# A change to a kernel

A Trainium2 kernel in raw Bass. Each change is traced through the code before it is run; then its result is given, and at the end why.

## The inputs

From the reference program:

~~~python
D_MODEL = 2048
BATCH = 1
SEQ = 256
DEPTH = 1
PLE_DIM = 256
MIX_WIDTH = D_MODEL
HG_KEY = 128
HG_VAL = 128
HG_WIDTH = MIX_WIDTH // 2
HG_HEADS = HG_WIDTH // HG_KEY
ATT_HEAD_DIM = 128
ATT_WIDTH = MIX_WIDTH - HG_WIDTH
ATT_HEADS = ATT_WIDTH // ATT_HEAD_DIM
DILATED_BRANCHES = ((128, 1), (512, 4), (2048, 16))
ATT_BLOCK = 128
CHUNK = 64
D_FF = 5632
CONV_WIDTH = 3
EPS = 1e-6
IN_SIZES = (HG_WIDTH, HG_WIDTH, HG_WIDTH, HG_WIDTH, ATT_WIDTH, ATT_WIDTH, ATT_WIDTH)
IN_COLS = sum(IN_SIZES)
MEM_LEN = 256
HEAD_DIM = 128
N_CONV_GROUPS = 4
CONV_W = N_CONV_GROUPS * HEAD_DIM
CONV_K = 31
N_FOX_HEADS = 8
FOX_W = N_FOX_HEADS * HEAD_DIM
N_MEM_HEADS = 4
MEM_W = N_MEM_HEADS * HEAD_DIM
MIX_W = CONV_W + FOX_W + MEM_W
Q_BLOCK = 128
FORGET_BIAS_INIT = 2.0
D_IN = 3 * CONV_W + 4 * FOX_W + N_FOX_HEADS + 2 * MEM_W
_drawn_inputs = setup_inputs
def setup_inputs(seed=0):
    out = dict(first_inputs(seed))
    for name, value in second_inputs(seed + 1).items():
        if name != "x":
            out[name + "_2"] = value
    return out
def setup_inputs(seed=0):
    import zlib
    import numpy as np
    out = dict(_drawn_inputs(seed))
    spreads = {}
    factors = {'conv_b': 3.489,
     'mem_2': 3.391,
     'norm_g_2': 4.972,
     'mem_norm_g_2': 8.0,
     'b_f_2': 64.0,
     'conv_b_2': 39.043,
     'conv_ln_g_2': 42.152,
     'conv_ln_b_2': 171.871,
     'w_mem_kv_2': 3.228}
    for name, (base, spread) in spreads.items():
        noise = np.random.default_rng([zlib.crc32(name.encode()), seed]).standard_normal(out[name].shape)
        drawn = base * np.exp(spread * noise) if base else spread * noise
        out[name] = __import__('jax').numpy.asarray(drawn.astype(out[name].dtype))
    for name, factor in factors.items():
        out[name] = (out[name] * factor).astype(out[name].dtype)
    return out
~~~

## The kernel

This version passes the check below. Parts that the changes do not touch are left out, as marked.

~~~python
from contextlib import ExitStack
import numpy as np
import concourse.bass as bass
from concourse import mybir
F32 = mybir.dt.float32
F32R = mybir.dt.float32r
BF16 = mybir.dt.bfloat16
U8 = mybir.dt.uint8
ALU = mybir.AluOpType
ACT = mybir.ActivationFunctionType
AX_X = mybir.AxisListType.X
P = 128
T = 256
D = 2048
KT = D // P
HEADS = 8
MEM_HEADS = 4
GROUPS = 4
TAPS = 31
FF = 5632
FT = FF // P
DOWN_CELLS = 11
BW = KT * P
NS = 4
# ... lines 25 to 28 left out
FOX_ROWS = 2 * PARTS * HEADS
QUARTERS = 4
# ... lines 31 to 34 left out
G_OUT, U_OUT = 61, 61
G_FILL, U_FILL = 77, 77
G_UP, U_UP = 80, 80
G_DOWN, U_DOWN = 168, 168
# ... lines 39 to 58 left out
class Chain:
    def __init__(self, eng, sem):
        self.eng, self.sem, self.base, self.j = eng, sem, 0, 0
    def link(self, ins):
        self.j += 1
        ins.then_inc(self.sem, 1)
        self.eng.wait_ge(self.sem, self.base + self.j)
    def enter(self, i, per):
        self.start, self.per = self.base + self.j, per
        self.base, self.j = self.start + i * per, 0
    def leave(self, n):
        assert self.j == self.per, f"{self.sem}: {self.j} steps in the loop's body, {self.per} stated"
        self.base, self.j = self.start + n * self.per, 0
def build(nc, a, out):
    with ExitStack() as ctx:
        def sem(name):
            return ctx.enter_context(nc.semaphore(name))
# ... lines 76 to 81 left out
        def over(name, region_at, offset, shape, dt=F32):
            return nc.alloc_sbuf_tensor_at(name, shape, dt, offset=region_at + offset)
        stage_at = at[0]
        stage = sb("stage", [P, NS, BW])
        wlo = over("wlo", stage_at, 0, [P, NS, BW], F32R)
        whi = sb("whi", [P, NS, BW], F32R)
# ... lines 88 to 96 left out
        mkv = sb("mkv", [P, HEADS, T])
        small = sb("small", [P, 2, T])
        tmp = sb("tmp", [P, 2, T])
        rstd = sb("rstd", [P, T])
        acc = sb("acc", [P, T])
        cols = sb("cols", [P, 32])
        dummy = sb("dummy", [P, 2])
        conv_at = at[0]
        lmask = sb("lmask", [P, LEVELS, 2 * P], U8)
        mult = sb("mult", [P, 3 * P], BF16)
        bias_att = sb("bias_att", [P, 3 * P], BF16)
        upb = over("upb", conv_at, 0, [P, 2, T + 2])
# ... lines 109 to 111 left out
        a_at = at[0]
        act_a = sb("act_a", [P, KT, 2 * T], F32R)
        big_at = at[0]
        big = sb("big", [P, FT, 2 * T], F32R)
        KB = 1024
# ... lines 117 to 151 left out
        eq = work0("eq", [P, T])
        eg = work0("eg", [P, T])
        on1 = work0("on1", [P, T])
        osq = work0("osq", [P, T])
        osb = work0("osb", [P, T])
        var = work0("var", [P, T])
        sm = work0("sm", [P, 3 * P])
        pT = work0("pT", [P, 3 * P])
# ... lines 160 to 166 stand in the diff
        xs_p = act_a[:, 8:10, :]
        xs_h = big[:, 0:KT, :]
        pe_out = over("pe_out", big_at, 32 * KB, [P, KT, T])
        pg_x = over("pg_x", big_at, 48 * KB, [P, 2, T])
        pg_s = over("pg_s", big_at, 50 * KB, [P, 2, T])
        xs_y = big[:, 0:KT, :]
        xs_cv = big[:, 40:44, :]
# ... lines 174 to 208 left out
        h4 = over("h4", a_at, 0, [P, KT, T])
        o_out = over("o_out", a_at, 16 * KB, [P, KT, T])
        assert at[0] <= nc.sbuf_top, at[0] - nc.sbuf_top
        ps = ctx.enter_context(nc.psum_tensor("ps", [P, 2, 2 * T], F32))
        ps_lev = ctx.enter_context(nc.psum_tensor("ps_lev", [P, 2, 2, T], F32))
        ps_sc = ctx.enter_context(nc.psum_tensor("ps_sc", [P, 2 * T], F32))
        ps_t = ctx.enter_context(nc.psum_tensor("ps_t", [P, 2 * T], F32))
# ... lines 216 to 221 stand in the diff
        def s(name):
            if name not in S:
# ... lines 224 to 235 stand in the diff
        def event(name):
            kind, n = once[name]
            return s(kind), n
# ... lines 239 to 246 stand in the diff
        def step(name, n):
            kind, before = steps[name]
            return s(kind), n + before
        w_landed = [sem(f"w_landed{i}") for i in range(NS)]
        w_hi, w_lo, w_used = sem("w_hi"), sem("w_lo"), sem("w_used")
        part_made, small_ready, out_free = sem("part_made"), sem("small_ready"), sem("out_free")
        vector_step, scalar_step, pool_step = sem("vector_step"), sem("scalar_step"), sem("pool_step")
# ... lines 254 to 256 left out
        def output_made(eng, g, o, last, before):
            eng.wait_ge(*((w_used, g + 1) if o == last else (part_made, before + o + 1)))
# ... lines 259 to 261 left out
        def x_part(c):
            return slice(KT + c * KT * T // QUARTERS if c else 0, KT + (c + 1) * KT * T // QUARTERS)
# ... lines 264 to 268 left out
        def quarter(c):
            return slice(c * KT // QUARTERS, (c + 1) * KT // QUARTERS)
# ... lines 271 to 273 left out
        def _(sp):
            def load(g, source, slot):
                if not (isinstance(g, int) and g < NS):
                    sp.wait_ge(w_used, g - (NS - 1))
                width = source.shape[-1]
                sp.dma_start(stage[:, slot, 0:width], source).then_inc(w_landed[slot], 16)
            def load_run(start, count, source):
                n = count // NS
                with sp.Fori(0, n) as i:
                    for j in range(NS):
                        load(start + i * NS + j, source[i * NS + j], (start + j) % NS)
                for j in range(n * NS, count):
                    load(start + j, source[j], (start + j) % NS)
            def constant(dst, name, done="consts_in"):
                full = tuple(slice(None) for _ in dst.shape)
                sp.dma_start(dst[full], a[name]).then_inc(s(done), 16)
            for c in range(QUARTERS):
                part = cells_of(c)
# ... lines 292 to 295 left out
            sp.dma_start(vec[:, :], a["vec"]).then_inc(s("consts_in"), 16)
# ... lines 297 to 301 left out
            load(5, a["w_a"][5], 1)
            load(6, a["w_a"][6], 2)
            load(7, a["w_a"][7], 3)
            constant(mem_raw, "memT", "mem_in")
            load_run(2 * NS, G_OUT - 2 * NS, a["w_a"][2 * NS:G_OUT])
            load_run(G_OUT, NS, a["w_a"][G_OUT:G_OUT + NS])
# ... lines 308 to 320 stand in the diff
            load_run(G_DOWN + 4, G_PE - G_DOWN - 4, a["w_down"][4:])
            load_run(G_PE, G_CONV + 4 - G_PE, a["w_b"])
            sp.wait_ge(s("h3_ready"), KT)
            sp.dma_start(bias_fox, a["bias_fox"]).then_inc(s("fox_in"), 16)
            sp.dma_start(wfg[:, :, :], a["wfg"]).then_inc(s("fox_in"), 16)
            sp.dma_start(fox_rows[:, :], a["fox_rows"]).then_inc(s("fox_in"), 16)
            load_run(G_CONV + 4, N_BLOCKS - G_CONV - 4, a["w_b"][G_CONV + 4 - G_PE:])
            for c in range(QUARTERS):
                sp.wait_ge(*(s("o_ready"), c + 1) if c < QUARTERS - 1 else (s("o_last"), 1))
                sp.dma_start(out[:, quarter(c), :], o_out[:, quarter(c), :]).then_inc(s("out_done"), 16)
            sp.wait_ge(s("out_done"), QUARTERS * 16)
        @block.scalar
        def _(act):
            chain = Chain(act, scalar_step)
            link = chain.link
            def hi(start, i, per, j, cells=KT):
                slot = (start + j) % NS
                act.wait_ge(w_landed[slot], i * (16 * per // NS) + 16 * ((start + j) // NS + 1))
                act.activation(whi[:, slot, 0:cells * P], stage[:, slot, 0:cells * P], ACT.Copy).then_inc(w_hi, 1)
            def evac(u, b, ahead=0):
                act.wait_ge(w_used, u + ahead + 1)
                act.wait_ge(out_free, u + 1)
                act.activation(small[:, b, :], ps[:, b, T:2 * T], ACT.Copy).then_inc(small_ready, 1)
# ... lines 344 to 347 left out
            def norm(t, name):
                inverse_root(t, event(name + "_ms"), event(name + "_norm")[0])
            def split_hi(dst, src, done, scale=1.0):
                act.activation(dst, src, ACT.Copy, scale=scale).then_inc(step(done, 0)[0] if done in steps else s(done), 1)
            for c in range(QUARTERS):
                act.dma_start(x_in[:, x_part(c)], a["xT"][:, x_part(c)]).then_inc(s(f"x_in{c}"), 16)
            act.wait_ge(out_free, 2)
            act.activation(dummy[:, 1:2], dummy[:, 0:1], ACT.Copy).then_inc(small_ready, 2)
            for c in range(QUARTERS):
                act.wait_ge(s(f"x_in{c}"), 16)
                act.activation(squares[:, quarter(c), :], h[:, quarter(c), :], ACT.Square).then_inc(step("x_squared", 0)[0], 1)
# ... lines 359 to 491 left out
            recurrence_out(HEADS - 1)
            for j in range(4):
                evac(U_OUT + j, (j + 1) % 2)
                hi(G_OUT, 0, 0, j + 3)
            with act.Fori(0, 3) as i:
                for j in range(4):
# ... lines 498 to 521 stand in the diff
                w = [vec[:, bass.ds(V["conv"] + 4 * block + c, 1)] for c in (2, 3)]
                act.wait_ge(s("up_ready"), block + 1)
                act.activation(cy[:, b, :], upb[:, b, 2:T + 2], ACT.Identity, scale=w[0], bias=w[1])\
                   .then_inc(s("tap_made"), 1)
            def split_gated(pair):
                act.wait_ge(s("gv_done"), pair + 1)
                act.activation(big[:, bass.ds(pair, 1), 0:T], cy[:, 1:2, :], ACT.Copy).then_inc(s("xs_g_hi"), 1)
            def mlp_pairs(i, first=False, last=False):
# ... lines 530 to 545 stand in the diff
                        hi(G_UP, i, 4, 2 * q + 4, DOWN_CELLS if last else KT)
# ... lines 547 to 558 stand in the diff
                        act.wait_ge(w_used, G_DOWN + 8 * i + j + 1)
                        act.wait_ge(out_free, U_DOWN + 2 * i + j // 4 + 1)
                        act.activation(small[:, j // 4, :], ps[:, j // 4, T:2 * T], ACT.Copy).then_inc(small_ready, 1)
                    if last and j == 7:
                        act.activation(dummy[:, 1:2], ones[:, 0:1], ACT.Ln)
                    hi(G_DOWN, i, 8, j + 3, KT if last and j + 3 >= 8 else DOWN_CELLS)
            with act.Fori(0, KT // 2 - 1) as i:
# ... lines 566 to 570 left out
            def keep(outputs):
                for o in outputs:
                    output_made(act, G_PE + o // 8, o % 8, 7, o // 8 * 7)
                    act.activation(pe_out[:, o, :], whole_outputs[o % 4], ACT.Copy).then_inc(s("pe_kept"), 1)
            def split_h2(c):
                act.wait_ge(*step("h2_ready", c) if c else event("h2_first"))
                act.activation(xs_h[:, quarter(c), 0:T], h[:, quarter(c), :], ACT.Copy).then_inc(s("xs_h_hi"), 1)
# ... lines 578 to 734 left out
        def _(dve):
            chain = Chain(dve, vector_step)
            link = chain.link
            def lo(start, i, per, j, cells=KT):
                dve.wait_ge(w_hi, i * per + (start + j + 1))
                slot = (start + j) % NS
                part = slice(0, cells * P)
                dve.tensor_tensor(wlo[:, slot, part], stage[:, slot, part], whi[:, slot, part].bitcast(F32),
                                  ALU.subtract).then_inc(w_lo, 1)
            def add(u, b, dst=None):
                dve.wait_ge(small_ready, u + 1)
                dve.tensor_tensor(tmp[:, b, :] if dst is None else dst, ps[:, b, 0:T], small[:, b, :],
                                  ALU.add).then_inc(out_free, 1)
# ... lines 748 to 759 left out
            def mean_square(src, n, done):
                dve.tensor_scalar(n, src, 1.0 / D, EPS, ALU.mult, ALU.add).then_inc(event(done)[0], 1)
# ... lines 762 to 820 left out
            def place_levels(i, levels):
                for n in levels:
# ... lines 823 to 827 left out
                    if n == 0:
                        dst, made = diag, made.rearrange("p (c t) -> p c t", c=2)
                    else:
                        m = 2 ** (n - 1)
                        dst, mask = odd(diag, m), odd(mask, m)
# ... lines 833 to 983 left out
            with dve.Fori(0, 3) as i:
                for j in range(4):
                    add(U_OUT + 4 + 4 * i + j, (j + 1) % 2, dst=mixed[:, bass.ds(4 + 4 * i + j, 1), :].squeeze(1))
                    lo(G_OUT + 4, i, 4, j + 3)
            dve.wait_ge(*event("mixed_summed"))
            mean_square(ps_a, rstd[:, :], "mixed_ms")
            dve.wait_ge(*step("mixed_gain", KT))
            dve.wait_ge(*event("mixed_norm"))
# ... lines 992 to 997 stand in the diff
            def split_h1(c):
                for k in range(KT)[quarter(c)]:
                    dve.wait_ge(*step("xs_u_hi", k + 1))
# ... lines 1001 to 1023 stand in the diff
                dve.wait_ge(s("tap_made"), block + 1)
                link(dve.scalar_tensor_tensor(out=cy[:, b, :], in0=upb[:, b, 1:T + 1], scalar=w[1], in1=cy[:, b, :],
                                              op0=ALU.mult, op1=ALU.add))
                dve.scalar_tensor_tensor(out=cy[:, b, :], in0=upb[:, b, 0:T], scalar=w[0], in1=cy[:, b, :],
                                         op0=ALU.mult, op1=ALU.add).then_inc(s(done), 1)
            def gate(pair):
                conv(2 * pair + 1, 1, "val_conv")
                dve.wait_ge(s("gelu_done"), pair + 1)
                dve.wait_ge(s("val_conv"), pair + 1)
                dve.tensor_tensor(cy[:, 1, :], cy[:, 1, :], gl[:, :], ALU.mult).then_inc(s("gv_done"), 1)
            def split_gated(pair):
                dve.wait_ge(s("xs_g_hi"), pair + 1)
                dve.tensor_tensor(big[:, bass.ds(pair, 1), T:2 * T], cy[:, 1:2, :],
                                  big[:, bass.ds(pair, 1), 0:T].bitcast(F32), ALU.subtract).then_inc(s("xs_g"), 1)
            def mlp_pairs(i, first=False, last=False):
# ... lines 1039 to 1055 stand in the diff
                        add(u + 1, 1)
                        conv(2 * pair, 0, "gate_conv")
                        lo(G_UP, i, 4, 2 * q + 4, DOWN_CELLS if last else KT)
            mlp_pairs(0, first=True)
            with dve.Fori(0, FT // 2 - 2) as n:
                chain.enter(n, 4)
                mlp_pairs(n + 1)
                chain.leave(FT // 2 - 2)
# ... lines 1064 to 1069 stand in the diff
                        add(U_DOWN + 2 * i + j // 4, j // 4, dst=y[:, bass.ds(2 * i + j // 4, 1), :].squeeze(1))
                    if not (last and j >= 6):
                        lo(G_DOWN, i, 8, j + 3, KT if last and j + 3 >= 8 else DOWN_CELLS)
            with dve.Fori(0, KT // 2 - 1) as i:
                down_pair(i)
            for k in range(2):
                dve.wait_ge(s("xs_p_hi"), k + 1)
# ... lines 1077 to 1079 left out
            def split_h2(c):
                dve.wait_ge(s("xs_h_hi"), c + 1)
                dve.tensor_tensor(xs_h[:, quarter(c), T:2 * T], h[:, quarter(c), :],
                                  xs_h[:, quarter(c), 0:T].bitcast(F32), ALU.subtract).then_inc(s("xs_h"), 1)
            lo(G_PE, 0, 0, 1)
            dve.wait_ge(*event("y_summed"))
            mean_square(ps_a, rstd[:, :], "y_ms")
            lo(G_PE, 0, 0, 2)
            dve.wait_ge(*step("y_gain", KT))
            dve.wait_ge(*event("y_norm"))
# ... lines 1090 to 1232 left out
                    dve.tensor_scalar(mu[:, :], uc_square, 1.0 / (GROUPS * P), EPS, ALU.mult, ALU.add).then_inc(event("uc_ms")[0], 1)
# ... lines 1234 to 1306 left out
        def _(pool):
            chain = Chain(pool, pool_step)
            link = chain.link
            def halve(t, n, dst, done):
                while n > 2:
                    n //= 2
                    link(pool.tensor_tensor(t[:, 0:n, :], t[:, 0:n, :], t[:, n:2 * n, :], ALU.add))
                pool.tensor_tensor(dst, t[:, 0, :], t[:, 1, :], ALU.add).then_inc(event(done)[0], 1)
# ... lines 1315 to 1345 left out
            def squares_and_gain(count, tile, sq, ready, done, gain):
                link(pool.memset(acc[:, :], 0.0))
                total = acc[:, :].unsqueeze(1)
                with pool.Fori(0, count) as i:
                    chain.enter(i, 1)
                    ready(i)
                    link(pool.tensor_tensor(sq, tile(i), tile(i), ALU.mult))
                    pool.tensor_tensor(total, total, sq, ALU.add).then_inc(step(done + "_acc", 0)[0], 1)
                    if gain is not None:
                        g = column(gain, i).unsqueeze(2).to_broadcast([P, 1, T])
# ... lines 1356 to 1364 stand in the diff
                by_norm = rstd[:, :].unsqueeze(1).to_broadcast([P, KT // QUARTERS, T])
                last = quarter(QUARTERS - 1)
                pool.wait_ge(*step(name + "_gain", KT))
                link(pool.tensor_tensor(t[:, last, :], t[:, last, :], by_norm, ALU.mult))
                for c in range(1, QUARTERS):
# ... lines 1370 to 1396 stand in the diff
            residual(y, "y")
            squares_and_gain(KT, lambda i: h[:, bass.ds(i, 1), :], sq3.unsqueeze(1),
                             lambda i: pool.wait_ge(s("h3_ready"), i + 1), "h3", None)
            def add_tap(i, j):
                made = (sg_c, usq)[j % 2]
                for half in range(2):
                    pair = slice(2 * half, 2 * half + 2)
# ... lines 1404 to 1406 left out
                    pool.tensor_tensor(uc[:, pair, :], uc[:, pair, :], made[:, pair, :], ALU.add).then_inc(s("product_added"), 1)
# ... lines 1408 to 1414 left out
            pool.tensor_tensor(sg_c[:, 2, :], sg_c[:, 0, :], sg_c[:, 1, :], ALU.add).then_inc(event("uc_sum")[0], 1)
            pool.wait_ge(*event("usq_ready"))
            link(pool.tensor_tensor(usq[:, 0:2, :], usq[:, 0:2, :], usq[:, 2:4, :], ALU.add))
            pool.tensor_tensor(usq[:, 0, :], usq[:, 0, :], usq[:, 1, :], ALU.add).then_inc(event("usq_sum")[0], 1)
            pool.wait_ge(*event("h3_ms"))
# ... lines 1420 to 1422 left out
            link(pool.tensor_tensor(h4[:, KT - 1, :], h4[:, KT - 1, :],
                                    column("final_g", KT - 1).to_broadcast([P, T]), ALU.mult))
            pool.wait_ge(*step("h4_gain", KT - 1))
            pool.wait_ge(*event("h4_norm"))
            by_norm = rstd[:, :].unsqueeze(1).to_broadcast([P, KT // QUARTERS, T])
            last = quarter(QUARTERS - 1)
            pool.tensor_tensor(o_out[:, last, :], h4[:, last, :], by_norm, ALU.mult).then_inc(s("o_last"), 1)
# ... lines 1430 to 1437 stand in the diff
                    if ready is not None:
                        ready(c)
                    ins = product(slot, c, xs[:, c, :], bank, opens and n == 0, closes and n == len(order) - 1)
                return ins
            def await_block(start, i, per, j, u):
                pe.wait_ge(w_lo, i * per + (start + j + 1))
                pe.wait_ge(out_free, u + 1)
            def whole(start, i, per, j, u, bank, xs, order=tuple(range(KT)), ready=None):
                await_block(start, i, per, j, u)
                cells((start + j) % NS, bank, xs, order, ready=ready).then_inc(w_used, 1)
            def column_sums(dst, srcs, waits, done):
                for n, src in enumerate(srcs):
                    pe.wait_ge(*waits(n))
                    ins = pe.matmul(dst, ones[:, :], src, start=n == 0, stop=n == len(srcs) - 1)
                ins.then_inc(event(done)[0], 1)
            def turn(dst, src, done, inc=1):
                ins = pe.transpose(dst, src, ident[:, :])
                if inc:
                    ins.then_inc(s(done), 1)
            def masked_scores(q, k, terms):
                for t, (c0, c1) in enumerate(((0, P), (P, 3 * P))):
# ... lines 1459 to 1461 left out
                    ins = pe.matmul(ps_sc[:, c0:c1], q[:, rows], k[:, 0:n], start=not terms(rows, n), stop=True)
# ... lines 1463 to 1466 left out
            def recurrence_summed(n):
                wait(pe, "osq_ready", n + 1)
                wait(pe, "lev_used", (n + 1) * LEVELS)
                pe.matmul(ps_lev[:, 1, 0, :], ones[:, :], osq[:, :], start=True, stop=True).then_inc(s("o_summed"), 1)
# ... lines 1471 to 1478 left out
            def levels(i, which):
                for n in which:
# ... lines 1481 to 1485 left out
                    if n < LEVELS:
                        width = P if n == 0 else P // 2
                        for c in range(2):
                            tile = slice(c * P, c * P + P)
                            ins = pe.matmul(ps_lev[:, n // 2 % 2, n % 2, c * width:(c + 1) * width], keys[:, tile],
                                            queries[:, tile] if n == 0 else odd(queries[:, tile], 2 ** (n - 1)),
                                            start=True, stop=True)
                    else:
                        ins = pe.matmul(ps_cross, keys[:, 0:P], queries[:, P:T], start=True, stop=True)
# ... lines 1495 to 1524 left out
            def first_head():
# ... lines 1526 to 1529 left out
                for c in range(QUARTERS):
                    for g, dst in enumerate(first_outputs):
                        pe.wait_ge(*first_landed(g, c))
                        for k in range(KT)[quarter(c)]:
                            if g == 0:
                                pe.wait_ge(s("xg"), k + 1)
                            ins = pe.matmul(dst, stage[:, g, k * P:(k + 1) * P], xg[:, k, :], start=k == 0, stop=k == KT - 1)
# ... lines 1537 to 1539 left out
                cells(2, 0, act_a, range(KT),
                      ready=lambda c: pe.wait_ge(s("xs_x"), c * QUARTERS // KT + 1)).then_inc(w_used, 1)
# ... lines 1542 to 1605 left out
            await_block(G_OUT, 0, 0, 0, U_OUT)
# ... lines 1607 to 1609 left out
            await_block(G_OUT, 0, 0, 1, U_OUT + 1)
# ... lines 1611 to 1615 left out
            for j in range(2):
                cells((G_OUT + j) % NS, (j + 1) % 2, xs_mix, late, opens=False).then_inc(w_used, 1)
            for j in range(2, 4):
                whole(G_OUT, 0, 0, j, U_OUT + j, (j + 1) % 2, xs_mix)
            with pe.Fori(0, 3) as i:
                for j in range(4):
                    whole(G_OUT + 4, i, 4, j, U_OUT + 4 + 4 * i + j, (j + 1) % 2, xs_mix)
            await_block(G_FILL, 0, 0, 0, U_FILL)
# ... lines 1624 to 1642 stand in the diff
                    pe.wait_ge(w_lo, G_DOWN + 8 * i + j + 1)
                    if part == 0:
                        pe.wait_ge(out_free, U_DOWN + 2 * i + bank + 1)
                    if j < 4:
                        pe.wait_ge(s("xs_g"), DOWN_CELLS * (part + 1))
                    for c in range(DOWN_CELLS):
                        k = DOWN_CELLS * part + c
                        ins = product((G_DOWN + j) % NS, c, big[:, k, :], bank, k == 0, k == FT - 1)
                    ins.then_inc(w_used, 1)
            def parts(g, outs, last, per, xs, kept=None):
                pe.wait_ge(w_lo, g + 1)
                for o in outs:
# ... lines 1655 to 1657 left out
                    for c in range(per):
# ... lines 1659 to 1662 left out
                        ins = pe.matmul(place, wlo[:, g % NS, cell], x_hi, start=False, stop=c == per - 1)
                    ins.then_inc(w_used if o == last else part_made, 1)
# ... lines 1665 to 1669 left out
            for j in range(4):
                whole(G_PG, 0, 0, j, U_PG + j, j % 2, xs_h,
                      ready=None if j else lambda c: pe.wait_ge(s("xs_h"), c * QUARTERS // KT + 1))
# ... lines 1673 to 1676 left out
            for j in range(2):
                await_block(G_CONV, 0, 0, j, U_CONV + j)
                cells((G_CONV + j) % NS, j, act_a, range(late), closes=False,
                      ready=None if j else lambda c: pe.wait_ge(s("xs_n"), c + 1))
            for j in range(2):
                cells((G_CONV + j) % NS, j, act_a, range(late, KT), opens=False,
                      ready=None if j else lambda c: pe.wait_ge(s("xs_n"), c + 1)).then_inc(w_used, 1)
# ... lines 1684 to 1687 left out
            for k in range(KT):
                ins = pe.matmul(ps_t[0:FOX_ROWS, 0:T], wfg[:, k, :], h[:, k, :], start=k == 0, stop=k == KT - 1)
# ... lines 1690 to 1722 left out
                for t in range(2):
                    for m in range(2):
                        turn(ps_t[:, m * T + t * P:m * T + t * P + P], fs[:, t * T + m * P:t * T + m * P + P],
                             "mp_turned", t and m)
            def memory_out(n):
                pe.wait_ge(s("mvtok_ready"), n + 1)
                pe.wait_ge(s("mpT_ready"), n + 1)
# ... lines 1730 to 1736 stand in the diff
                memory_turned(n - 1) if n else fox_turned(HEADS - 1)
                whole(G_MEM, 0, 0, 2 * n + 1, u + 1, 1, act_a)
                memory_out(n - 1) if n else fox_out(HEADS - 1)
                pe.wait_ge(s("mq_ready"), n + 1)
                for t in range(2):
                    ins = pe.matmul(ps_sc[:, t * T:t * T + T], fqT[:, t * P:t * P + P], mkv[:, n, :], start=True, stop=True)
                ins.then_inc(s("msc_ready"), 1)
# ... lines 1744 to 1760 left out
            with pe.Fori(0, 4) as i:
                for j in range(4):
                    whole(G_OUT2, i, 4, j, U_OUT2 + 4 * i + j, j % 2, xs_y, order,
                          ready=None if j else lambda c: c == 0 and pe.wait_ge(s("xs_yc"), GROUPS))
            column_sums(ps_a, [acc[:, :], sq4[:, 1, :]],
                        lambda n: event("h4_last_sq") if n else step("h4_acc", KT - 1), "h4_summed")
def kernel(**inputs):
# ... lines 1768 to 1779 left out
    hq, hf, hi, hg, aq, ak, av = (blocks(w) for w in np.split(w_in, 7, axis=1))
    mkv = blocks(get["w_mem_kv_2"][0])
# ... lines 1782 to 1785 left out
    w_a = np.concatenate([mix, blocks(get["w_out"][0]), mkv[[0, 1, HEADS - 1]], up])
# ... lines 1787 to 1792 left out
    conv = np.stack([blocks(cv_a), blocks(cv_b)], axis=1).reshape(2 * GROUPS, P, BW)
    fox = np.stack([blocks(fq), blocks(fk), blocks(fv), blocks(fg)], axis=1).reshape(4 * HEADS, P, BW)
    mem = np.stack([blocks(mq), blocks(mg)], axis=1).reshape(2 * MEM_HEADS, P, BW)
# ... lines 1796 to 1802 left out
    for part in range(PARTS):
# ... lines 1804 to 1842 left out
~~~

## The check

Each version is built for the chip and then run in the instruction-level simulator with its race detector on. The run must end, and the outputs must be finite and agree with the reference within bounds. A version can fail by a data race, a semaphore race, a deadlock, NaN or inf, wrong values, a read of memory that it has not written, or a refusal by the build. The simulator fills memory that was never written with NaN and refuses most reads of bytes that still belong to an earlier tile.

## Change 1, to the kernel above

~~~diff
--- before.py
+++ after.py
@@ -160,7 +160,8 @@
         mixed = over("mixed", big_at, 64 * KB, [P, KT, T])
         sq1 = over("sq1", big_at, 80 * KB, [P, T])
         rstd_mem = over("rstd_mem", big_at, 86 * KB, [P, T])
-        mem_again = over("mem_again", a_at, 0, [P, KT, T])
+        mem_again = over("mem_again", big_at, 48 * KB, [P, KT, T])
+        first_up = over("first_up", big_at, 82 * KB, [P, 2, T])
         y = over("y", a_at, 0, [P, KT, T])
         p_raw = over("p_raw", a_at, 20 * KB, [P, 2, T])
         sq2 = over("sq2", a_at, 22 * KB, [P, T])
@@ -216,6 +217,7 @@
         bank_a = ctx.enter_context(nc.psum_tensor("bank_a", [P, 2 * T], F32))
         ps_a, ps_cross = bank_a[:, 0:T], bank_a[:, T:T + P]
         ps_b = ctx.enter_context(nc.psum_tensor("ps_b", [P, 2 * T], F32))[:, 0:T]
+        wide_banks = [ps_lev[:, b, :, :].rearrange("p a b -> p (a b)") for b in range(2)]
         first_outputs = [ps_lev[:, 0, 0, :], ps_lev[:, 1, 0, :]]
         whole_outputs = [ps_lev[:, 0, 0, :], ps_lev[:, 1, 0, :], ps_sc[:, 0:T], ps_t[:, 0:T]]
         S = {}
@@ -224,12 +226,12 @@
                 S[name] = sem(name)
             return S[name]
         once = {name: (kind, n + 1) for kind, names in (
-            ("summed", ("x_summed", "mixed_summed", "mem_summed", "h1_summed", "y_summed", "h3_summed", "uc_summed",
+            ("summed", ("x_summed", "mixed_summed", "h1_summed", "mem_summed", "y_summed", "h3_summed", "uc_summed",
                         "usq_summed", "h4_summed")),
-            ("mean_square", ("x_ms", "mixed_ms", "mem_ms", "h1_ms", "y_ms", "h3_ms", "uc_ms", "h4_ms")),
-            ("normed", ("x_norm", "mixed_norm", "mem_norm", "h1_norm", "y_norm", "h3_norm", "uc_norm", "h4_norm")),
-            ("squares_added", ("x_sum", "mem_sum", "h1_sum", "uc_sum", "usq_sum")),
-            ("first_added", ("h1_first", "h2_first")),
+            ("mean_square", ("x_ms", "mixed_ms", "h1_ms", "mem_ms", "y_ms", "h3_ms", "uc_ms", "h4_ms")),
+            ("normed", ("x_norm", "mixed_norm", "h1_norm", "mem_norm", "y_norm", "h3_norm", "uc_norm", "h4_norm")),
+            ("squares_added", ("x_sum", "h1_sum", "mem_sum", "uc_sum", "usq_sum")),
+            ("first_added", ("h2_first",)),
             ("vector_made", ("wfg_ready", "z_abs", "usq_ready", "cs_ready")),
             ("scalar_made", ("z_exp", "z_ln", "cl_sig", "h4_last_sq")),
         ) for n, name in enumerate(names)}
@@ -239,8 +241,8 @@
         steps = {name: (kind, n * count) for kind, count, names in (
             ("square_added", KT, ("mixed_acc", "y_acc", "h3_acc", "h4_acc")),
             ("gain_put", KT, ("mixed_gain", "y_gain", "h4_gain")),
-            ("norm_put", QUARTERS - 1, ("mixed_scaled", "y_scaled")),
-            ("residual_put", QUARTERS - 1, ("h1_ready", "h2_ready")),
+            ("norm_put", QUARTERS - 1, ("y_scaled",)),
+            ("residual_put", QUARTERS - 1, ("h2_ready",)),
             ("tile_high", KT, ("xs_mem_hi", "xs_u_hi")),
             ("quarter_squared", QUARTERS, ("x_squared", "h1_sq")),
         ) for n, name in enumerate(names)}
@@ -308,13 +310,13 @@
             sp.wait_ge(s("mix_done"), HEADS)
             for c in range(2 * QUARTERS):
                 load(G_OUT + NS + c, a["w_a"][G_OUT + NS + c], (G_OUT + NS + c) % NS)
-                q = quarter(c % QUARTERS)
                 if c < QUARTERS:
-                    sp.dma_start(mem_again[:, q, :], a["memT"][:, q, :]).then_inc(s("mem_back"), 16)
-                else:
-                    part = x_part(c - QUARTERS)
+                    part = x_part(c)
                     sp.dma_start(x_in[:, part], a["xT"][:, part]).then_inc(s("x_back"), 16)
-            load_run(G_OUT + 3 * NS, G_DOWN - G_OUT - 3 * NS, a["w_a"][G_OUT + 3 * NS:G_DOWN])
+            load_run(G_OUT + 3 * NS, G_UP - G_OUT - 3 * NS, a["w_a"][G_OUT + 3 * NS:G_UP])
+            load_run(G_UP, NS, a["w_a"][G_UP:G_UP + NS])
+            sp.dma_start(mem_again[:, :, :], a["memT"]).then_inc(s("mem_back"), 16)
+            load_run(G_UP + NS, G_DOWN - G_UP - NS, a["w_a"][G_UP + NS:G_DOWN])
             load_run(G_DOWN, 4, a["w_down"][0:4])
             sp.wait_ge(w_used, G_DOWN)
             sp.dma_start(p_raw[:, :, :], a["pT"]).then_inc(s("p_in"), 16)
@@ -498,24 +500,24 @@
                     evac(U_OUT + 4 + 4 * i + j, (j + 1) % 2)
                     hi(G_OUT + 4, i, 4, j + 3)
             norm(rstd[:, :], "mixed")
-            evac(U_FILL, 1)
-            hi(G_FILL, 0, 0, 3)
-            evac(U_FILL + 1, 0)
-            hi(G_FILL, 0, 0, 4)
             def split_h1(c):
-                act.wait_ge(*step("h1_ready", c) if c else event("h1_first"))
+                act.wait_ge(s("h1_made"), c + 1)
                 for k in range(KT)[quarter(c)]:
                     split_hi(act_a[:, k, 0:T], h[:, k, :], "xs_u_hi", column("ln_ffn_pre", k))
             def square_h1(c):
                 act.activation(mixed[:, quarter(c), :], h[:, quarter(c), :], ACT.Square).then_inc(step("h1_sq", 0)[0], 1)
+            evac(U_FILL, 1)
+            hi(G_FILL, 0, 0, 3)
             split_h1(0)
+            square_h1(0)
+            evac(U_FILL + 1, 0)
+            hi(G_FILL, 0, 0, 4)
             split_h1(1)
+            square_h1(1)
             evac(U_FILL + 2, 1)
+            hi(G_FILL, 0, 0, 5)
             split_h1(2)
-            square_h1(0)
-            square_h1(1)
             split_h1(3)
-            hi(G_FILL, 0, 0, 5)
             square_h1(2)
             square_h1(3)
             def first_tap(block, b):
@@ -530,16 +532,26 @@
                 for q in range(2):
                     u = U_UP + 4 * i + 2 * q
                     pair = 2 * i + q
-                    if not (first and q):
+                    if first and not q:
+                        hi(G_UP, 0, 4, 3)
+                        for n, bank in enumerate(wide_banks):
+                            act.wait_ge(w_used, u + n + 1)
+                            act.wait_ge(out_free, u + n + 1)
+                            act.activation(small[:, n, :], bank[:, T:2 * T], ACT.Copy).then_inc(small_ready, 1)
+                        evac(u + 2, 0)
+                        hi(G_UP, 0, 4, 4)
+                        hi(G_UP, 0, 4, 5)
+                        norm(rstd[:, :], "h1")
+                        evac(u + 3, 1)
+                        first_tap(0, 0)
+                    elif first:
+                        hi(G_UP, 0, 4, 6)
+                        split_gated(0)
+                        first_tap(2, 0)
+                        act.wait_ge(s("xs_g"), 1)
+                    else:
                         evac(u, 0)
-                    hi(G_UP, i, 4, 2 * q + 3, DOWN_CELLS if last and q else KT)
-                    if first and not q:
-                        evac(u + 1, 1)
-                        norm(rstd[:, :], "h1")
-                        first_tap(2 * pair, 0)
-                        evac(u + 2, 0)
-                        hi(G_UP, i, 4, 4)
-                    else:
+                        hi(G_UP, i, 4, 2 * q + 3, DOWN_CELLS if last and q else KT)
                         split_gated(pair - 1)
                         first_tap(2 * pair, 0)
                         evac(u + 1, 1)
@@ -547,12 +559,12 @@
                     first_tap(2 * pair + 1, 1)
                     act.wait_ge(s("gate_conv"), pair + 1)
                     act.activation(gl[:, :], cy[:, 0, :], ACT.Gelu_apprx_tanh).then_inc(s("gelu_done"), 1)
-            norm(rstd_mem[:, :], "mem")
             mlp_pairs(0, first=True)
             with act.Fori(0, FT // 2 - 2) as n:
                 mlp_pairs(n + 1)
             mlp_pairs(FT // 2 - 1, last=True)
             split_gated(FT - 1)
+            norm(rstd_mem[:, :], "mem")
             def down_pair(i, last=False):
                 for j in range(8):
                     if j % 4 == 3:
@@ -992,6 +1004,9 @@
             by_norm = rstd[:, :].unsqueeze(1).to_broadcast([P, KT // QUARTERS, T])
             def normed(t, c, name):
                 dve.tensor_tensor(t[:, quarter(c), :], t[:, quarter(c), :], by_norm, ALU.mult).then_inc(step(name, 0)[0], 1)
+            def h1_made(c):
+                link(dve.tensor_tensor(mixed[:, quarter(c), :], mixed[:, quarter(c), :], by_norm, ALU.mult))
+                dve.tensor_tensor(h[:, quarter(c), :], h[:, quarter(c), :], mixed[:, quarter(c), :], ALU.add).then_inc(s("h1_made"), 1)
             def add_first(t, scaled, done):
                 dve.wait_ge(*step(scaled, 1))
                 dve.tensor_tensor(h[:, quarter(0), :], h[:, quarter(0), :], t[:, quarter(0), :], ALU.add).then_inc(event(done)[0], 1)
@@ -1001,23 +1016,21 @@
                     dve.scalar_tensor_tensor(out=act_a[:, k, T:2 * T], in0=h[:, k, :], scalar=column("ln_ffn_pre", k),
                                              in1=act_a[:, k, 0:T].bitcast(F32), op0=ALU.mult, op1=ALU.subtract)\
                        .then_inc(s("xs_u"), 1)
+            dve.wait_ge(s("x_back"), QUARTERS * 16)
+            h1_made(0)
+            split_h1(0)
             add(U_FILL, 1, dst=mkv[:, 0, :])
             lo(G_FILL, 0, 0, 3)
-            normed(mixed, 0, "mixed_scaled")
-            dve.wait_ge(s("x_back"), QUARTERS * 16)
-            add_first(mixed, "mixed_scaled", "h1_first")
-            normed(mixed, 1, "mixed_scaled")
-            normed(mixed, 2, "mixed_scaled")
+            h1_made(1)
+            split_h1(1)
             add(U_FILL + 1, 0, dst=mkv[:, 1, :])
-            split_h1(0)
-            split_h1(1)
             lo(G_FILL, 0, 0, 4)
+            h1_made(2)
+            h1_made(3)
             split_h1(2)
             split_h1(3)
             add(U_FILL + 2, 1, dst=mkv[:, HEADS - 1, :])
             lo(G_FILL, 0, 0, 5)
-            dve.wait_ge(*event("mem_summed"))
-            mean_square(ps_sc[:, 0:T], rstd_mem[:, :], "mem_ms")
             link(dve.memset(upb[:, :, 0:2], 0.0))
             def conv(block, b, done):
                 w = [vec[:, bass.ds(V["conv"] + 4 * block + c, 1)] for c in range(2)]
@@ -1039,17 +1052,25 @@
                 for q in range(2):
                     u = U_UP + 4 * i + 2 * q
                     pair = 2 * i + q
-                    if not (first and q):
-                        add(u, 0)
                     if first and not q:
-                        lo(G_UP, i, 4, 3)
-                        add(u + 1, 1)
+                        for n, bank in enumerate(wide_banks):
+                            dve.wait_ge(small_ready, u + n + 1)
+                            dve.tensor_tensor(first_up[:, n, :], bank[:, 0:T], small[:, n, :], ALU.add).then_inc(out_free, 1)
+                        lo(G_UP, 0, 4, 3)
+                        add(u + 2, 0)
+                        lo(G_UP, 0, 4, 4)
                         dve.wait_ge(*event("h1_summed"))
                         mean_square(ps_b, rstd[:, :], "h1_ms")
-                        conv(2 * pair, 0, "gate_conv")
-                        add(u + 2, 0)
-                        lo(G_UP, i, 4, 4)
+                        lo(G_UP, 0, 4, 5)
+                        add(u + 3, 1)
+                        conv(0, 0, "gate_conv")
+                    elif first:
+                        gate(0)
+                        lo(G_UP, 0, 4, 6)
+                        split_gated(0)
+                        conv(2, 0, "gate_conv")
                     else:
+                        add(u, 0)
                         gate(pair - 1)
                         lo(G_UP, i, 4, 2 * q + 3, DOWN_CELLS if last and q else KT)
                         split_gated(pair - 1)
@@ -1064,6 +1085,8 @@
             mlp_pairs(FT // 2 - 1, last=True)
             gate(FT - 1)
             split_gated(FT - 1)
+            dve.wait_ge(*event("mem_summed"))
+            mean_square(ps_sc[:, 0:T], rstd_mem[:, :], "mem_ms")
             def down_pair(i, last=False):
                 for j in range(8):
                     if j % 4 == 3:
@@ -1356,9 +1379,6 @@
                         pool.tensor_tensor(tile(i), tile(i), g, ALU.mult).then_inc(step(done + "_gain", 0)[0], 1)
                     pool.wait_ge(*step(done + "_acc", i + 1))
                     chain.leave(count)
-            pool.wait_ge(s("mem_back"), QUARTERS * 16)
-            link(pool.tensor_tensor(mem_again[:, :, :], mem_again[:, :, :], mem_again[:, :, :], ALU.mult))
-            halve(mem_again, KT, rstd_mem[:, :], "mem_sum")
             squares_and_gain(KT, lambda i: mixed[:, bass.ds(i, 1), :], sq1[:, :].unsqueeze(1),
                              lambda i: pool.wait_ge(out_free, U_OUT + i + 3), "mixed", "ln_mix_post")
             def residual(t, name):
@@ -1370,27 +1390,39 @@
                     if c < QUARTERS - 1:
                         pool.wait_ge(*step(name + "_scaled", c + 1))
                     pool.tensor_tensor(h[:, quarter(c), :], h[:, quarter(c), :], t[:, quarter(c), :], ALU.add)\
-                        .then_inc(step({"mixed": "h1", "y": "h2"}[name] + "_ready", 0)[0], 1)
-            pool.wait_ge(*event("mixed_norm"))
-            pool.wait_ge(s("x_back"), QUARTERS * 16)
-            residual(mixed, "mixed")
+                        .then_inc(step("h2_ready", 0)[0], 1)
+            pool.wait_ge(s("xs_u"), KT)
             for c in range(1, QUARTERS):
                 pool.wait_ge(*step("h1_sq", c + 1))
                 link(pool.tensor_tensor(mixed[:, quarter(0), :], mixed[:, quarter(0), :], mixed[:, quarter(c), :], ALU.add))
             halve(mixed, KT // QUARTERS, acc[:, :], "h1_sum")
             pool.wait_ge(*event("h1_norm"))
-            def token_norm(i):
+            def token_norm(i, first=False):
                 for q in range(4):
                     n = 4 * i + q
                     pool.wait_ge(out_free, U_UP + n + 3)
                     wait(pool, "gate_conv" if q % 2 == 0 else "val_conv", 2 * i + q // 2)
-                    pool.tensor_tensor(upb[:, q % 2, 2:T + 2], tmp[:, q % 2, :], rstd[:, :], ALU.mult).then_inc(s("up_ready"), 1)
-            token_norm(0)
+                    src = first_up[:, q, :] if first and q < 2 else tmp[:, q % 2, :]
+                    pool.tensor_tensor(upb[:, q % 2, 2:T + 2], src, rstd[:, :], ALU.mult).then_inc(s("up_ready"), 1)
+            def memory_square(k):
+                tile = mem_again[:, bass.ds(k, 1), :]
+                link(pool.tensor_tensor(sq1[:, :].unsqueeze(1), tile, tile, ALU.mult))
+                link(pool.tensor_tensor(rstd_mem[:, :], rstd_mem[:, :], sq1[:, :], ALU.add))
+            token_norm(0, first=True)
+            pool.wait_ge(s("mem_back"), 16)
+            link(pool.memset(rstd_mem[:, :], 0.0))
+            with pool.Fori(0, KT // 2) as n:
+                chain.enter(n, 4)
+                token_norm(n + 1)
+                memory_square(2 * n)
+                memory_square(2 * n + 1)
+                chain.leave(KT // 2)
+            pool.memset(dummy[:, 0:1], 0.0).then_inc(event("mem_sum")[0], 1)
+            with pool.Fori(0, FT // 2 - 1 - KT // 2) as n:
+                token_norm(n + 1 + KT // 2)
             pool.wait_ge(*event("mem_norm"))
-            pool.tensor_tensor(mkv[:, :, :], mkv[:, :, :], rstd_mem[:, :].unsqueeze(1).to_broadcast([P, HEADS, T]),
-                               ALU.mult).then_inc(s("mkv_ready"), 1)
-            with pool.Fori(0, FT // 2 - 1) as n:
-                token_norm(n + 1)
+            for k in range(HEADS):
+                pool.tensor_tensor(mkv[:, k, :], mkv[:, k, :], rstd_mem[:, :], ALU.mult).then_inc(s("mkv_ready"), 1)
             squares_and_gain(KT, lambda i: y[:, bass.ds(i, 1), :], sq2[:, :].unsqueeze(1),
                              lambda i: pool.wait_ge(out_free, U_DOWN + i + 3), "y", "ln_ffn_post")
             pool.wait_ge(*event("y_norm"))
@@ -1430,8 +1462,9 @@
         @block.tensor
         def _(pe):
             def product(slot, c, act, bank, start, stop):
-                pe.matmul(ps[:, bank, :], whi[:, slot, c * P:(c + 1) * P], act, start=start, stop=False)
-                return pe.matmul(ps[:, bank, T:2 * T], wlo[:, slot, c * P:(c + 1) * P], act[:, 0:T],
+                dst = ps[:, bank, :] if isinstance(bank, int) else bank
+                pe.matmul(dst, whi[:, slot, c * P:(c + 1) * P], act, start=start, stop=False)
+                return pe.matmul(dst[:, T:2 * T], wlo[:, slot, c * P:(c + 1) * P], act[:, 0:T],
                                  start=False, stop=stop)
             def cells(slot, bank, xs, order, opens=True, closes=True, ready=None):
                 for n, c in enumerate(order):
@@ -1624,19 +1657,28 @@
             cells(G_FILL % NS, 1, xs_mem, range(KT // 2), closes=False)
             column_sums(ps_a, [acc[:, :]], lambda n: step("mixed_acc", KT), "mixed_summed")
             cells(G_FILL % NS, 1, xs_mem, range(KT // 2, KT), opens=False).then_inc(w_used, 1)
-            column_sums(ps_sc[:, 0:T], [rstd_mem[:, :]], lambda n: event("mem_sum"), "mem_summed")
             whole(G_FILL, 0, 0, 1, U_FILL + 1, 0, xs_mem)
             whole(G_FILL, 0, 0, 2, U_FILL + 2, 1, xs_mem)
-            for j in range(2):
-                whole(G_UP, 0, 0, j, U_UP + j, j % 2, act_a, ready=None if j else lambda c: pe.wait_ge(s("xs_u"), c + 1))
-            await_block(G_UP, 0, 0, 2, U_UP + 2)
-            cells((G_UP + 2) % NS, 0, act_a, range(KT // 2), closes=False)
+            for c in range(QUARTERS):
+                for j, bank in enumerate(wide_banks):
+                    if c == 0:
+                        pe.wait_ge(w_lo, G_UP + j + 1)
+                    ins = cells((G_UP + j) % NS, bank, act_a, range(KT)[quarter(c)], opens=c == 0, closes=c == QUARTERS - 1,
+                                ready=None if j else lambda c: pe.wait_ge(s("xs_u"), c + 1))
+                    if c == QUARTERS - 1:
+                        ins.then_inc(w_used, 1)
+            pe.wait_ge(w_lo, G_UP + 3)
+            pe.wait_ge(out_free, U_FILL + 4)
+            cells((G_UP + 2) % NS, 0, act_a, range(KT)).then_inc(w_used, 1)
+            pe.wait_ge(w_lo, G_UP + 4)
+            pe.wait_ge(out_free, U_FILL + 5)
+            cells((G_UP + 3) % NS, 1, act_a, range(3 * KT // 4), closes=False)
             column_sums(ps_b, [acc[:, :]], lambda n: event("h1_sum"), "h1_summed")
-            cells((G_UP + 2) % NS, 0, act_a, range(KT // 2, KT), opens=False).then_inc(w_used, 1)
-            whole(G_UP, 0, 0, 3, U_UP + 3, 1, act_a)
+            cells((G_UP + 3) % NS, 1, act_a, range(3 * KT // 4, KT), opens=False).then_inc(w_used, 1)
             with pe.Fori(0, FT // 2 - 1) as i:
                 for j in range(4):
                     whole(G_UP + 4, i, 4, j, U_UP + 4 + 4 * i + j, j % 2, act_a)
+            column_sums(ps_sc[:, 0:T], [rstd_mem[:, :]], lambda n: event("mem_sum"), "mem_summed")
             with pe.Fori(0, KT // 2) as i:
                 for j in range(8):
                     part, bank = j % 4, j // 4
@@ -1730,7 +1772,7 @@
                 wait(pe, "mo_done", n)
                 pe.matmul(ps_a, fvtok[:, 0, :], fpT[:, 0:T], start=True, stop=False)
                 pe.matmul(ps_a, fvtok[:, 1, :], fpT[:, T:2 * T], start=False, stop=True).then_inc(s("mo_ready"), 1)
-            pe.wait_ge(s("mkv_ready"), 1)
+            pe.wait_ge(s("mkv_ready"), HEADS)
             for n in range(MEM_HEADS):
                 u = U_MEM + 2 * n
                 whole(G_MEM, 0, 0, 2 * n, u, 0, act_a)
~~~

### Trace

1. The diff, in order.
 - `mem_again` moves to `big_at` + 48 KB (16 KB long); `first_up` is new at `big_at` + 82 KB (2 KB).
 - `wide_banks` gives two 512-column views of `ps_lev`.
 - The `once` and `steps` tables put h1 before mem and drop `h1_first`, the `mixed_scaled` entry and `h1_ready`.
 - SP: `x_back` loads come earlier in the list; `mem_back` is one DMA after the first four UP loads.
 - Scalar: h1 splits wait on `h1_made`; the first UP group is rewritten; `norm(rstd_mem, "mem")` moves behind the last `split_gated`.
 - Vector: `h1_made` does scale and add; the first UP group is rewritten; `mem_ms` moves behind the last `split_gated`.
 - Pool: memory squares are interleaved with `token_norm`; the `mkv` scaling comes after all UP groups, eight increments.
 - Tensor: `product` accepts a bank view; the first two UP blocks go to `wide_banks`; `mem_summed` moves behind the UP loop; `mkv_ready` is waited to 8.

2. Map of `big`. `big` is `[P, FT, 2 * T]` with FT = 44, so one cell is 512*4 = 2048 bytes and cell k sits at 2k KB; the total is 88 KB. `mem_again` 48 to 64 KB covers cells 24 to 31. `mixed` 64 to 80 KB covers cells 32 to 39. `sq1` is the high half of cell 40. `first_up` is cell 41. `rstd_mem` at 86 KB, 1 KB long, is the high half of cell 43 = FT-1. All of these must be dead before `split_gated` of that pair writes `big[:, pair, 0:T]`.

3. Does the `mem_again` DMA overwrite bytes still in use? The last load ahead of it, g = 83, waits `w_used` >= 80, so every block through 79 (the three G_FILL blocks, 77 to 79) has completed on the tensor engine. The place of `xs_mem` is in a line left out, but no G_FILL matmul can be outstanding. The run counts: 73 to 79 is 7 loads, 80 to 83 is 4, 84 to 167 is 84; together they equal the old span. That closes it as far as print shows.

4. Is `mem_again` dead before pair 24 is written? Pool's loop takes n = 0..7: `token_norm(1)`..`token_norm(8)`, with squares k = 0,1 up to 14,15, each step linked. `chain.enter(n, 4)` matches two links in each of two `memory_square` calls. The second loop runs `token_norm(9)` to `token_norm(21)`, 13 trips; 1+8+13 = 22 = FT/2. Pair 24 needs `up_ready` from `token_norm(12)`, which Pool issues after all links on the squares were waited for. `sq1` (cell 40) closes by the same line.

5. The first UP group: are the counts right? An add of output u leaves `out_free` at u+3, since the pool waits `U_UP + n + 3` for output n. Block G_UP+2 goes into `ps` bank 0, last used by U_FILL+1 = 78, freed at 81 = U_FILL+4. Bank 1 was last used by 79, freed at 82 = U_FILL+5. Scalar's evacuation of output 80 waits `out_free` 81, freeing `small[0]` from output 78. These agree.

6. Can the first group hang? Tensor needs `w_lo` for block 83; vector gives it with `lo(G_UP, 0, 4, 3)` after adding the two wide outputs, which depend only on blocks 80 and 81. `h1_sum` needs `xs_u` 16 and `h1_sq`, issued by scalar before `mlp_pairs(0)`. `h1_ms` is made after `h1_summed`, and scalar's `norm` comes after that. `token_norm(0, first=True)` reads `first_up` after `out_free` 83 and 84 for q = 0 and 1. No cycle appears.

7. Are h1 operands ordered? `h1_made(c)` links the product on `mixed` before the add to `h`, and vector waited for `x_back` 64 and for `mixed_norm`. Scalar's `square_h1` overwrites `mixed[quarter]` after `h1_made` c+1. Pool adds quarters after `h1_sq` c+1, and waits `xs_u` 16, so nothing of `mixed` is read early.

8. Now `rstd_mem`. Before the change its whole life ended before `token_norm(1)`: the old Pool code scaled `mkv` after `mem_norm` and ahead of the loop. Now the accumulation ends in loop trip n = 7, but the tensor read `column_sums(ps_sc[:, 0:T], [rstd_mem[:, :]], ...)` stands after the whole UP loop. Question: what orders that read before pair 43 writes cell 43? Scalar's `split_gated(43)` does `act.activation(big[:, bass.ds(pair, 1), 0:T], ...)` on bytes 86 to 87 KB, exactly `rstd_mem`. It waits only `gv_done` 44. That chain goes back to `w_used` of block 167, signalled by a matmul issued before the column sum. No semaphore runs from the column sum to scalar ahead of that write; `mem_summed` is waited on by vector only, and later. The pair is unordered.

9. The next accesses are worse. Vector's sequence is `gate(FT - 1)`, `split_gated(FT - 1)`, `dve.wait_ge(*event("mem_summed"))`, then `mean_square(ps_sc[:, 0:T], rstd_mem[:, :], "mem_ms")`. The last writes 86 to 87 KB, where the high half of gated cell 43 was just stored. Scalar's `norm(rstd_mem[:, :], "mem")` takes the same tile. The down projection reads cell k = 11*3+10 = 43 in every output, `product(..., big[:, k, :], ...)`, after only `xs_g` 44, which vector's `split_gated(43)` increments before `mean_square`. So tensor's read of cell 43 and vector's write to it have no order. Vector's `split_gated(43)` also reads the same high half, and the following vector write carries no wait for it other than `mem_summed`.

10. Could that be harmless because the alias is not real? `rstd_mem = over("rstd_mem", big_at, 86 * KB, [P, T])` is unchanged, and 43*2048 = 88064 = 86*1024. `over` places at `region_at + offset`, and `act_a` and `big` are separate `sb` regions. The overlap stands. Since the Trainium skill's overview says engines run in parallel and meet only through semaphores, unsynchronised access to one memory is a hazard.

11. Remaining places. `mem_summed` into `ps_sc`: vector reads it after the event. `mkv_ready` reaches 8 by eight increments, and tensor waits 8. `dst[:, T:2 * T]` of a `wide_banks` view stays in one 2 KiB bank, 512 fp32. The dummy `memset` carrying `mem_sum` follows linked steps.

12. Weighing. Steps 8 and 9 give unordered accesses to `big[:, 43, 0:T]`, present on every schedule as missing order. The first met is the column sum's read against scalar's write of pair 43, then vector's `mean_square` against the down matmuls. Cell 43 would also hold a variance in place of gated data, which would spoil values, but the race should be reported earlier. The forecast is a data race.

Verdict before the run: it fails with a data race (chance of passing: 4 in 100).

### Result

The version failed with a data race.

~~~text
RaceCondition: Single-core race (core 0)
WRITE(big_71) without proper synchronization with prior op READ(rstd_mem_103) which is PE instruction #5618, but this WRITE is only synchronized with PE instructions through #5617.
Prior Instruction I-6760 :  PE Matmult wait:S[squares_added]>=3 out=[dt.float32@ps_sc_set:[[512, 128], [1, 256]]] in=[dt.float32@rstd_mem_103_set:[[256, 128], [1, 256]], dt.float32@ones_55_set:[[128, 128], [1, 128]]] start_tensor_calc=True stop_tensor_calc=True tile_size=(128, 128) tile_position=(0, 0)  update:S[summed]++1
Current Instruction I-1229 : ACT Activation wait:S[gv_done]>=44 out=[dt.float32r@big_71_set+22016:[[22528, 128], [1, 256]]] in=[dt.float32@cy_68_set+256:[[512, 128], [1, 256]], 0, 1, 0] func=ActivationFunctionType.Copy  update:S[xs_g_hi]++1
~~~

## Trying a fix

Steps 8 and 9 found it: PE #5618, the matmul on `rstd_mem_103`, against scalar's I-1229 at `big_71` + 22016 elements, cell 43. Both sum and root need memory outside `big`; `acc` and `rstd` have gaps there, so the later writes move too.

~~~diff
--- before.py
+++ after.py
@@ -565,5 +565,5 @@
             mlp_pairs(FT // 2 - 1, last=True)
             split_gated(FT - 1)
-            norm(rstd_mem[:, :], "mem")
+            norm(rstd[:, :], "mem")
             def down_pair(i, last=False):
                 for j in range(8):
@@ -1087,5 +1087,5 @@
             split_gated(FT - 1)
             dve.wait_ge(*event("mem_summed"))
-            mean_square(ps_sc[:, 0:T], rstd_mem[:, :], "mem_ms")
+            mean_square(ps_sc[:, 0:T], rstd[:, :], "mem_ms")
             def down_pair(i, last=False):
                 for j in range(8):
@@ -1408,8 +1408,8 @@
                 tile = mem_again[:, bass.ds(k, 1), :]
                 link(pool.tensor_tensor(sq1[:, :].unsqueeze(1), tile, tile, ALU.mult))
-                link(pool.tensor_tensor(rstd_mem[:, :], rstd_mem[:, :], sq1[:, :], ALU.add))
+                link(pool.tensor_tensor(acc[:, :], acc[:, :], sq1[:, :], ALU.add))
             token_norm(0, first=True)
             pool.wait_ge(s("mem_back"), 16)
-            link(pool.memset(rstd_mem[:, :], 0.0))
+            link(pool.memset(acc[:, :], 0.0))
             with pool.Fori(0, KT // 2) as n:
                 chain.enter(n, 4)
@@ -1423,5 +1423,5 @@
             pool.wait_ge(*event("mem_norm"))
             for k in range(HEADS):
-                pool.tensor_tensor(mkv[:, k, :], mkv[:, k, :], rstd_mem[:, :], ALU.mult).then_inc(s("mkv_ready"), 1)
+                pool.tensor_tensor(mkv[:, k, :], mkv[:, k, :], rstd[:, :], ALU.mult).then_inc(s("mkv_ready"), 1)
             squares_and_gain(KT, lambda i: y[:, bass.ds(i, 1), :], sq2[:, :].unsqueeze(1),
                              lambda i: pool.wait_ge(out_free, U_DOWN + i + 3), "y", "ln_ffn_post")
@@ -1679,5 +1679,5 @@
                 for j in range(4):
                     whole(G_UP + 4, i, 4, j, U_UP + 4 + 4 * i + j, j % 2, act_a)
-            column_sums(ps_sc[:, 0:T], [rstd_mem[:, :]], lambda n: event("mem_sum"), "mem_summed")
+            column_sums(ps_sc[:, 0:T], [acc[:, :]], lambda n: event("mem_sum"), "mem_summed")
             with pe.Fori(0, KT // 2) as i:
                 for j in range(8):
~~~

`acc` is free once pool has waited for `h1_norm`, and its reset for y follows `mem_norm`. `rstd` is last read for h1 by the final `token_norm`, which vector's last `conv` follows through `up_ready` and `tap_made`; y's mean square comes after pool's `mkv` products. No count or space changes. The remaining risk is a left-out use of `acc`, `rstd` or `mkv_ready`, or a later fault in the down phase that the race hid. Passing is likely. Chance of passing: 86 in 100.

The patched version passed the check.

The run confirms that the race is gone and that the check finds no other fault in the patched version, on the simulator only, since the patched version was not run on a chip. The patch cures the fault: no wait or count changes, and no overlap or part of the change is given up. Putting the root in `rstd` rests on left-out lines not using that tile before y's mean square. The alias `rstd_mem` stays declared with no printed use.

## Why change 1 failed

The deciding rule, from the Trainium skill's overview, is that two engines need a semaphore between them for accesses to the same memory when at least one of them writes. In the earlier kernel the column sum, `norm(rstd_mem[:, :], "mem")` and the `mkv` scaling all came before Pool's remaining `token_norm` trips, so `up_ready` held pair 43 back.

A second fault lay in the same alias: a scratch tile's last write has to come before the data that share its bytes arrive, or its writes after those data are last read. Here `mean_square` and `norm` overwrite the gated cell 43 before the down projection reads it. A chip would be harmed: the code itself replaces cell 43 whichever side wins the race (not run).

The trace in hindsight. The forecast was right. Step 8 decided it: the column sum against scalar's write of pair 43, the very pair reported.

Step 9 is false in "after only `xs_g` 44" and in its conclusion that the tensor engine's read and vector's write "have no order": part 3 also waits `w_lo`, `G_DOWN + 8 * i + j + 1` = 172 for i = 0, j = 3. Vector reaches 171 in the last `mlp_pairs`; the 172nd comes from `down_pair(0)`, issued after `mean_square`, and needs a `hi` issued after scalar's `norm`. So cell 43 is overwritten first: for the tensor engine's read and vector's write, likely a refused read in the simulator, or wrong values on a chip, rather than a second race. Step 12 repeats this with "`mean_square` against the down matmuls".

The patched version has neither fault. Step 3 rested partly on the left-out place of `xs_mem`; the pass settles that doubt for the simulator.

To carry over. When a computation is moved later past a loop that progressively fills a buffer, recompute which cell each overlaid scratch tile occupies, and check that its last read is waited for before that cell is written and its last write comes before the cell's data arrive, or that its writes come after those data are last read.
